# A change to a kernel

A Trainium2 kernel in Tile for eight cores. Each change is traced through the code before it is run; then its result is given, and at the end why.

## The inputs

From the reference program:

~~~python
D_MODEL = 1024
BATCH = 1
SEQ = 1024
DEPTH = 1
GRID_W = 64
CTX_LEN = 256
D_POOL = 1024
POOL_GROUPS = 4
POOL_WINDOWS = (2, 4, 8, 16)
POOL_GW = D_POOL // POOL_GROUPS
D_LRU = 1024
LRU_BLOCKS = 8
LRU_BW = D_LRU // LRU_BLOCKS
LRU_CONV_W = 4
LRU_C = 8.0
D_FF = 3 * D_MODEL
FFN_CONV_W = 3
N_MOD = 6
EPS = 1e-6
D_IN = D_POOL + 2 * D_LRU + 2 * D_MODEL
SPLITS = (D_POOL, D_POOL + D_LRU, D_POOL + 2 * D_LRU, D_POOL + 2 * D_LRU + D_MODEL)
kernel_name = 'hybrid_pool_rglru_convffn_dit_block'
_drawn_inputs = setup_float32
def setup_float32(seed: int = 0) -> dict:
    key = jax.random.key(0)
    ks = jax.random.split(key, 32)
    f32 = jnp.float32
    def nrm(k, shape, scale):
        return jax.random.normal(k, shape, f32) * scale
    p_lam = jax.random.uniform(ks[19], (DEPTH, 2, D_LRU), f32, 0.9, 0.999)
    return {
        'x': nrm(ks[0], (BATCH, SEQ, D_MODEL), 1.0),
        'c': nrm(ks[1], (BATCH, D_MODEL), 1.0),
        'ctx': nrm(ks[2], (BATCH, CTX_LEN, D_MODEL), 1.0),
        'c_ctx': nrm(ks[3], (D_MODEL,), 1.0),
        'w_mod': nrm(ks[4], (DEPTH, D_MODEL, N_MOD * D_MODEL), D_MODEL ** -0.5),
        'b_mod': nrm(ks[5], (DEPTH, N_MOD * D_MODEL), 0.01),
        'g_pre_mix': 1.0 + nrm(ks[6], (DEPTH, D_MODEL), 0.05),
        'g_post_mix': 1.0 + nrm(ks[7], (DEPTH, D_MODEL), 0.05),
        'g_pre_ffn': 1.0 + nrm(ks[8], (DEPTH, D_MODEL), 0.05),
        'g_post_ffn': 1.0 + nrm(ks[9], (DEPTH, D_MODEL), 0.05),
        'w_in': nrm(ks[10], (DEPTH, D_MODEL, D_IN), D_MODEL ** -0.5),
        'pool_w': nrm(ks[11], (DEPTH, POOL_GROUPS, POOL_GW, POOL_GW), POOL_GW ** -0.5),
        'pool_scale': 1.0 + nrm(ks[12], (DEPTH, D_POOL), 0.1),
        'lru_conv_w': nrm(ks[13], (DEPTH, LRU_CONV_W, D_LRU), LRU_CONV_W ** -0.5),
        'lru_conv_b': nrm(ks[14], (DEPTH, D_LRU), 0.01),
        'lru_wa': nrm(ks[15], (DEPTH, 2, LRU_BLOCKS, LRU_BW, LRU_BW), LRU_BW ** -0.5),
        'lru_ba': nrm(ks[16], (DEPTH, 2, D_LRU), 0.01),
        'lru_wx': nrm(ks[17], (DEPTH, 2, LRU_BLOCKS, LRU_BW, LRU_BW), LRU_BW ** -0.5),
        'lru_bx': nrm(ks[18], (DEPTH, 2, D_LRU), 0.01),
        'lru_lambda': jnp.log(p_lam) - jnp.log1p(-p_lam),
        'w_proj_pool': nrm(ks[20], (DEPTH, D_POOL, D_MODEL), D_POOL ** -0.5),
        'w_proj_lru': nrm(ks[21], (DEPTH, D_LRU, D_MODEL), D_LRU ** -0.5),
        'w_out': nrm(ks[22], (DEPTH, D_MODEL, D_MODEL), D_MODEL ** -0.5),
        'w_up': nrm(ks[23], (DEPTH, D_MODEL, 2 * D_FF), D_MODEL ** -0.5),
        'ffn_conv_w': nrm(ks[24], (DEPTH, FFN_CONV_W, FFN_CONV_W, 1, D_FF), 1.0 / FFN_CONV_W),
        'ffn_conv_b': nrm(ks[25], (DEPTH, D_FF), 0.01),
        'w_down': nrm(ks[26], (DEPTH, D_FF, D_MODEL), D_FF ** -0.5),
    }
def setup_float32(seed=0):
    import zlib
    import numpy as np
    out = dict(_drawn_inputs(seed))
    spreads = {}
    factors = {'ctx': 22.851,
     'b_mod': 3.164,
     'lru_conv_b': 6.088,
     'lru_ba': 64.0,
     'lru_bx': 39.628,
     'ffn_conv_b': 8.0}
    for name, (base, spread) in spreads.items():
        noise = np.random.default_rng([zlib.crc32(name.encode()), seed]).standard_normal(out[name].shape)
        drawn = base * np.exp(spread * noise) if base else spread * noise
        out[name] = __import__('jax').numpy.asarray(drawn.astype(out[name].dtype))
    for name, factor in factors.items():
        out[name] = (out[name] * factor).astype(out[name].dtype)
    return out
def setup_inputs():
    return {k: jnp.asarray(v).astype(jnp.bfloat16) for k, v in setup_float32(0).items()}
~~~

## The kernel

This version passes the check below. Parts that the changes do not touch are left out, as marked.

~~~python
import numpy as np
import ml_dtypes
import concourse.bass as bass
from concourse import mybir
from concourse.replica_groups import logical_to_physical_core_id, get_dma_mask_from_physical, CoreAddress
BF = mybir.dt.bfloat16
F32 = mybir.dt.float32
AF = mybir.ActivationFunctionType
OP = mybir.AluOpType
ET = mybir.EngineType
GROUPS = [list(range(8))]
ALL = ("core_a", "core_b", "hbm")
def input_shard_spec():
    return {
# ... lines 15 to 23 left out
        "ffn_conv_w": (None, None, None, None, ALL),
        "ffn_conv_b": (None, ALL),
    }
def pool_factors():
    facs = []
    for w in (2, 4, 8, 16):
# ... lines 30 to 38 left out
        rr = np.stack([r[:, 2 * t + p // 64].T for t in range(8)], axis=1)
        cc = c[:, p % 64].T
        facs.append(np.concatenate([rr.reshape(128, 128), cc], axis=1))
    return np.stack(facs).astype(np.float32)
class Arena:
    def __init__(self, pool):
        self.pool, self.taken = pool, []
    def __call__(self, name, shape, dtype, first, last):
        size = int(np.prod(shape[1:])) * (4 if dtype == F32 else 2)
        size = (size + 31) // 32 * 32
        at = 0
        live = sorted((o, o + s) for o, s, f, l in self.taken if not (l < first or f > last))
# ... lines 51 to 54 left out
        self.taken.append((at, size, first, last))
        return self.pool.tile(shape, dtype, name=name, offset=at)
    def top(self):
        return max(o + s for o, s, _, _ in self.taken)
def kernel(tc, ins, outs):
    nc = tc.nc
    out = outs[0]
    eye = np.eye(128)
    ident_d = nc.inline_tensor(np.stack([eye, -eye]).astype(ml_dtypes.bfloat16), name="ident_c")
# ... lines 64 to 70 stand in the diff
            uid[0] += 1
            n = banks * (512 if dtype == F32 else 1024)
            return pp.tile([128, n], dtype, name=f"ps{uid[0]}", offset=bank * 2048)
        def small(name, shape, dtype=F32):
            return sm.tile(shape, dtype, name=name)
        def after(inst, on):
            tc.add_manual_dep(inst.ins, on.ins.name, mybir.DependencyInfo(mybir.DependencyClass.Sync, mybir.DependencyReason.DATA),
                              reason="keep the DMA queues free for the exchange")
            return inst
        ccol = small("ccol", [128, 16], BF)
        xown = small("xown", [128, 1024], BF)
        cown = small("cown", [32, 1024], BF)
        ident2 = small("ident2", [128, 2, 128], BF)
        ident, nident = ident2[:, 0, :], ident2[:, 1, :]
        with nc.allow_non_contiguous_dma("two vectors of 1024 as columns"):
            nc.sync.dma_start(out=ccol[:, 0:8], in_=ins["c"][0].rearrange("(k p) -> p k", p=128))
            nc.sync.dma_start(out=ccol[:, 8:16], in_=ins["c_ctx"][:].rearrange("(k p) -> p k", p=128))
        nc.scalar.dma_start(out=cown[:], in_=ins["ctx"][0])
        nc.scalar.dma_start(out=xown[:], in_=ins["x"][0])
        pid = nc.sync.partition_id()
        wmod1 = A("wmod1", [128, 8, 256], BF, 0, 0)
        w_mod_v = ins["w_mod"][0].rearrange("(k p) c -> p k c", p=128)
        nc.sync.dma_start(out=wmod1[:], in_=w_mod_v[:, :, bass.ds(pid * 256, 256)])
# ... lines 94 to 96 left out
        rows = {}
        nrow = {0: 0, 1: 0}
        def vrow(eng, which, key, ap, n):
            at = nrow[which]
            rows[key] = (which, at)
            eng.dma_start(out=(st_a, st_b)[which][at:at + n, :], in_=ap)
            nrow[which] += n
        vrow(nc.sync, 0, "b_mod1", ins["b_mod"][0, bass.ds(pid * 256, 256)].rearrange("(k p) -> k p", p=128), 2)
        vrow(nc.gpsimd, 0, "g_pre_mix", ins["g_pre_mix"][0].rearrange("(k p) -> k p", p=128), 8)
        vrow(nc.gpsimd, 0, "lam", ins["lru_lambda"][0], 2)
        vrow(nc.gpsimd, 0, "conv_w", ins["lru_conv_w"][0], 4)
        vrow(nc.gpsimd, 0, "conv_b", ins["lru_conv_b"][:, :], 1)
        vrow(nc.gpsimd, 0, "ba", ins["lru_ba"][0], 2)
        vrow(nc.gpsimd, 0, "bx", ins["lru_bx"][0], 2)
        win = [A(f"win{b}", [128, 8, 128], BF, 0, 2) for b in range(3)]
        wing = A("wing", [128, 8, 256], BF, 0, 2)
        w_in_v = ins["w_in"][0].rearrange("(k p) c -> p k c", p=128)
        def load_win(b):
            return nc.sync.dma_start(out=win[b][:], in_=w_in_v[:, :, bass.ds(pid * 128 + b * 1024, 128)])
        fac = small("fac", [128, 192])
        nc.sync.dma_start(out=fac[:], in_=fac_d[bass.ds(pid // 2, 1), :, :].rearrange("g p f -> (g p) f"))
        load_win(1)
        wa = small("wa", [128, 2, 128], BF)
        wx = small("wx", [128, 2, 128], BF)
        nc.sync.dma_start(out=wa[:], in_=ins["lru_wa"][0].rearrange("s o c d -> c (s o) d"))
        nc.sync.dma_start(out=wx[:], in_=ins["lru_wx"][0].rearrange("s o c d -> c (s o) d"))
# ... lines 123 to 171 stand in the diff
                nc.tensor.matmul(pm[:, 2 * b:2 * b + 2], lhsT=wmod1[:, k, b * 128:(b + 1) * 128], rhs=csb[:, :, k],
                                 start=k == 0, stop=k == 7)
        modl1 = small("modl1", [128, 2, 2])
        nc.vector.tensor_tensor(modl1[:], pm[:, 0:4].rearrange("p (b j) -> p b j", j=2),
                                col("b_mod1", 0, 2).unsqueeze(2).to_broadcast([128, 2, 2]), OP.add)
        moda1 = small("moda1", [128, 8, 4])
        hA = [A(f"hA{i}", [128, 8, 2, 160], BF, 0, 2) for i in range(4)]
        upc = A("upc", [128, 259], BF, 1, 2)
        upx = A("upx", [128, 1027], BF, 1, 2)
        pmat = A("pmat", [128, 8, 16, 64], BF, 0, 1)
        def make_pmat(eng, t):
# ... lines 183 to 219 stand in the diff
            for q in range(n):
                d = nc.sync.dma_start(out=tile[:, q * step:(q + 1) * step], in_=src[:, q * step:(q + 1) * step])
                if len(chain) >= lag:
                    after(d, chain[-lag])
                chain.append(d)
        pw = A("pw", [128, 4, 2, 256], BF, 0, 3)
        paced(pw, ins["pool_w"][0].rearrange("g (i c) d -> c g i d", c=128), 1)
        wpp = A("wpp", [128, 8, 1024], BF, 0, 3)
# ... lines 228 to 286 stand in the diff
            if d == 0:
                parts = ((256, 0, 256), (512, 256, 512), (1024, 768, 512))
                view = p[:, 256:1536]
            else:
                parts = ((0, 256, 512), (512, 768, 512), (1024, 0, 256))
                view = p[:, 0:1280]
            for po, xo, n in parts:
                nc.tensor.matmul(p[:, po:po + n], lhsT=w[:, d, :], rhs=xc[:, xo:xo + n], start=True, stop=True)
            return view
        xcd = (xc[:, 0:1280], xc[:, 256:1536])
        a, T, a2, ti = [], [], [], []
        for d in range(2):
            a.append(A(f"a{d}", [128, 1280], F32, 1, 2))
# ... lines 300 to 380 stand in the diff
        nc.vector.tensor_tensor(send2[:], h[0][:, 256:1280], h[1][:, 0:1024], OP.add)
# ... lines 382 to 395 stand in the diff
                                 start=k == 0, stop=k == 7)
        modl2 = small("modl2", [128, 4])
        nc.vector.tensor_tensor(modl2[:], pm2[:, 0:4], col("b_mod2", 0, 4), OP.add)
        moda2 = small("moda2", [128, 8, 4])
        with tc.collective(replica_groups=GROUPS, shared_outs=[moda2[:]], sems=1) as cc:
            inc = cc.remote_dma_broadcast_einops(moda2[:], modl2[:], remote_sem=cc.sems[0], repeat="R p f -> S p R f")
# ... lines 402 to 433 stand in the diff
        def project(w, src, gate0, dst, bank):
            for half in range(2):
                p = P(bank + half)
                for j4 in range(4):
                    j = half * 4 + j4
                    for k in range(8):
                        nc.tensor.matmul(p[:, j4 * 128:(j4 + 1) * 128], lhsT=w[:, k, j * 128:(j + 1) * 128], rhs=src[:, k, :],
                                         start=k == 0, stop=k == 7)
# ... lines 442 to 453 stand in the diff
            r = small(f"r_{name}", [128, 1])
# ... lines 455 to 460 stand in the diff
            nc.vector.reciprocal(r[:], r[:])
            return r
        pmx = [P(6), P(7)]
        vg = A("vg", [128, 1024], F32, 3, 3)
# ... lines 465 to 473 stand in the diff
            nc.vector.scalar_tensor_tensor(x1[:, sl], vg[:, sl], r1[:], xown[:, sl], OP.mult, OP.add)
        r2 = part_rstd([x1[:, 0:512], x1[:, 512:1024]], 1.0 / 1024, "pre")
        nc.scalar.activation(dummy[:], eps[:], AF.Gelu_apprx_tanh)
        h2 = A("h2", [128, 1024], BF, 3, 3)
        h2T = [A(f"h2T{i}", [128, 2, 128], BF, 3, 4) for i in range(4)]
        h2A = [A(f"h2A{i}", [128, 8, 2, 128], BF, 3, 4) for i in range(4)]
        for half in range(2):
            sl = slice(half * 512, (half + 1) * 512)
            pt = P(2 + half, BF)
            nc.vector.tensor_scalar(h2[:, sl], x1[:, sl], r2[:], None, OP.mult)
            for k4 in range(4):
                k = half * 4 + k4
                nc.tensor.transpose(pt[:, k4 * 128:(k4 + 1) * 128], h2[:, k * 128:(k + 1) * 128], ident)
            for k4 in range(4):
                k = half * 4 + k4
                dst, src = h2T[k // 2][:, k % 2, :], pt[:, k4 * 128:(k4 + 1) * 128]
                if k % 2 == 0:
                    nc.vector.tensor_scalar(dst, src, sc_f[:, k:k + 1], sh2[:, k:k + 1], OP.mult, OP.add)
                else:
                    nc.scalar.activation(dst, src, AF.Identity, scale=sc_f[:, k:k + 1], bias=sh2[:, k:k + 1])
        with tc.collective(replica_groups=GROUPS, shared_outs=[t[:] for t in h2A], sems=4) as cc:
            for i in range(4):
# ... lines 496 to 505 stand in the diff
        for i in range(6):
            d = nc.sync.dma_start(out=wdn[i][:], in_=w_dn_v[:, i * 4:(i + 1) * 4, :])
            after(d, sent if i < 2 else chain[-2])
            chain.append(d)
        PE_TAPS, DVE_TAPS = (1, 4, 7), (0, 2, 3, 5, 6, 8)
        fdiag = small("fdiag", [128, 3, 3, 128], BF)
        for i, t in enumerate(PE_TAPS):
            for b in range(3):
                nc.gpsimd.tensor_scalar(fdiag[:, i, b, :], ident, col("fcw", t * 3 + b), 0.0, OP.mult, OP.add)
# ... lines 515 to 525 left out
        def up_mm(b, hh, bank):
            p = [P(bank), P(bank + 1)]
            for k in range(8):
                for half in range(2):
                    nc.tensor.matmul(p[half][:], lhsT=wup[:, k, hh, b * 128:(b + 1) * 128], rhs=h2x(k, half), start=k == 0, stop=k == 7)
            return p
        def evac_g(b, p):
            for half in range(2):
                nc.scalar.copy(gp[b][:, 1 + half * 8:9 + half * 8, 1:65], p[half][:].rearrange("p (r c) -> p r c", r=8))
        def evac_u(b, p):
            for half in range(2):
                nc.scalar.copy(us[b][:, half * 512:(half + 1) * 512], p[half][:])
        def tap(b, t, lo=0, n=16):
            return gp[b][:, lo + t // 3:lo + t // 3 + n, t % 3:t % 3 + 64]
        def conv_pe(b, bank):
            p = [P(bank), P(bank + 1)]
            for half in range(2):
                for i, t in enumerate(PE_TAPS):
                    nc.tensor.matmul(p[half][:], lhsT=fdiag[:, i, b, :], rhs=tap(b, t, half * 8, 8), start=i == 0, stop=i == 2)
            return p
        def conv_dve(b, p):
            c = cv[b % 2]
            c3 = c[:].rearrange("p (r c) -> p r c", r=16)
            for i, t in enumerate(DVE_TAPS):
                w = col("fcw", t * 3 + b)
                if i == 0:
                    for half in range(2):
                        nc.vector.scalar_tensor_tensor(c3[:, half * 8:half * 8 + 8], tap(b, t, half * 8, 8), w,
                                                       p[half][:].rearrange("p (r c) -> p r c", r=8), OP.mult, OP.add)
                else:
                    nc.vector.scalar_tensor_tensor(c3, tap(b, t), w, c3, OP.mult, OP.add)
            for half in range(2):
                sl = slice(half * 512, (half + 1) * 512)
                nc.scalar.activation(ge[b][:, sl], c[:, sl], AF.Gelu_apprx_tanh, bias=col("fcb", b))
# ... lines 560 to 562 left out
        g0 = [P(0), P(1)]
        g1 = [P(2), P(3)]
        for k in range(8):
            for b, acc in ((0, g0), (1, g1)):
                for half in range(2):
                    nc.tensor.matmul(acc[half][:], lhsT=wup[:, k, 0, b * 128:(b + 1) * 128], rhs=h2x(k, half), start=k == 0, stop=k == 7)
# ... lines 569 to 586 left out
        nc.scalar.activation(dummy[:], eps[:], AF.Sqrt)
        glu(2)
        pf = [P(4 + q) for q in range(4)]
        order = [(b, r, q) for b in range(2) for r in range(8) for q in range(4)] + [(2, r, q) for q in range(4) for r in range(8)]
        seen = [0] * 4
        for b, r, q in order:
            kt = r * 3 + b
            nc.tensor.matmul(pf[q][:, :256], lhsT=gur[b][:, r, :], rhs=wdn[kt // 4][:, kt % 4, q * 256:(q + 1) * 256],
                             start=seen[q] == 0, stop=seen[q] == 23)
# ... lines 596 to 605 stand in the diff
        with tc.collective(replica_groups=GROUPS, shared_outs=[yall[:]], sems=4) as cc:
            for arm in tc.SwitchCoreId([ET.Pool], n=128):
                rank = arm.logical % 8
                here = [logical_to_physical_core_id(arm.logical - rank + j, 0) for j in range(8)]
                masks = [get_dma_mask_from_physical(s, here[0]) for s in here]
                dst = CoreAddress.from_physical(here[0])
                for q in range(4):
                    cc.remote_dma(yall[:, q, rank, :], yb[:, q, :], remote_sem=cc.sems[q], pid=dst.pnc, routing_id=dst.rid,
                                  dma_engine_mask=masks[rank])
                if rank == 0:
                    for q in range(4):
                        cc.wait_inc(cc.sems[q], sum(bin(m).count("1") for m in masks), acquire=[yall[:, q]])
# ... lines 618 to 620 left out
~~~

## The check

Each version is built for the chip and then run in the instruction-level simulator with its race detector on. The run must end, and the outputs must be finite and agree with the reference within bounds. A version can fail by a data race, a semaphore race, a deadlock, NaN or inf, wrong values, a read of memory that it has not written, or a refusal by the build. The simulator fills memory that was never written with NaN and refuses most reads of bytes that still belong to an earlier tile. Tile gives a tile its slot at its first write; tiles of one tag take their slots in the order in which the code first writes them, while other ready work may be reordered; a deadlock over slots is found when the kernel is built. The race detector takes semaphore waits and drains, with what follows from them, as order. Queue order serves between TensorE's matmuls and transposes, except in the row-tile case below; on another engine it does not order a compute instruction's write after an earlier compute instruction's read, whatever the distance. It also counts as data races, when nothing orders them, two engines on one PSUM bank and 32-partition quadrant, reads included; two matmuls from different row tiles of one tiling mode into one bank and quadrant; and two Pool instructions in which different Q7 cores both read or both write the same 16 partitions, the cores being counted from each operand's start partition. A wait on an engine's compute instruction covers its earlier compute instructions. Most reads of SBUF or PSUM bytes last written under another tensor's name are refused, padding included.

## Change 1, to the kernel above

~~~diff
--- before.py
+++ after.py
@@ -64,7 +64,7 @@
     fac_d = nc.inline_tensor(pool_factors(), name="poolfac_c")
     with tc.sbuf_pool(name="small", bufs=1) as sm, tc.sbuf_pool(name="arena", bufs=1) as big, \
             tc.psum_pool(name="psum", bufs=1) as pp, \
-            tc.manual_schedule(engines={ET.SP, ET.Activation, ET.Pool}):
+            tc.manual_schedule():
         A = Arena(big)
         uid = [0]
         def P(bank, dtype=F32, banks=1):
@@ -123,49 +123,50 @@
         eps = small("eps", [128, 1])
         nc.vector.memset(eps[:], 1e-6)
         dummy = small("dummy", [128, 1])
-        nc.scalar.activation(dummy[:], eps[:], AF.Tanh)
-        cth = small("cth", [128, 16])
-        nc.scalar.activation(cth[:], ccol[:], AF.Tanh, scale=0.5)
         nc.scalar.activation(dummy[:], eps[:], AF.Sqrt)
-        csil = small("csil", [128, 16])
-        nc.vector.scalar_tensor_tensor(csil[:], cth[:], 1.0, ccol[:], OP.add, OP.mult)
-        csb = small("csb", [128, 2, 8], BF)
-        nc.vector.tensor_scalar(csb[:].rearrange("p a k -> p (a k)"), csil[:], 0.5, None, OP.mult)
+        vca = small("vca", [128, 21])
+        vcb = small("vcb", [128, 66])
+        def col(key, i=0, n=1):
+            which, o = rows[key]
+            return (vca, vcb)[which][:, o + i:o + i + n]
         ssq = small("ssq", [128, 2])
-        nc.vector.memset(ssq[:], 1.0)
         junk = small("junk", [128, 1024], BF)
         junka = small("junka", [128, 1024], BF)
-        nc.scalar.activation(junka[0:32, :], cown[:], AF.Square, accum_out=ssq[0:32, 1:2])
-        nc.vector.scalar_tensor_tensor(junk[:], xown[:], 1.0, xown[:], OP.mult, OP.mult, accum_out=ssq[:, 0:1])
         rstd = small("rstd", [128, 2])
-        nc.scalar.activation(rstd[:], ssq[:], AF.Sqrt, scale=1.0 / 1024, bias=eps[:])
-        nc.vector.reciprocal(rstd[:], rstd[:])
         xs = A("xs", [128, 1024], BF, 0, 0)
         cs_ = A("cs_", [32, 1024], BF, 0, 0)
         sendh = [A(f"sendh{i}", [128, 4, 160], BF, 0, 2) for i in range(2)]
+        nc.scalar.activation(junka[0:32, :], cown[:], AF.Square, accum_out=ssq[0:32, 1:2])
+        nc.vector.scalar_tensor_tensor(junk[:], xown[:], 1.0, xown[:], OP.mult, OP.mult, accum_out=ssq[:, 0:1])
+        nc.scalar.activation(rstd[:, 0:1], ssq[:, 0:1], AF.Sqrt, scale=1.0 / 1024, bias=eps[:])
+        nc.scalar.activation(rstd[0:32, 1:2], ssq[0:32, 1:2], AF.Sqrt, scale=1.0 / 1024, bias=eps[0:32, :])
+        nc.vector.reciprocal(rstd[:, 0:1], rstd[:, 0:1])
         for i in range(2):
             sl = slice(i * 512, (i + 1) * 512)
             nc.vector.tensor_scalar(xs[:, sl], xown[:, sl], rstd[:, 0:1], None, OP.mult)
-            nc.vector.tensor_scalar(cs_[:, sl], cown[:, sl], rstd[0:32, 1:2], None, OP.mult)
+        nc.vector.reciprocal(rstd[0:32, 1:2], rstd[0:32, 1:2])
+        nc.vector.tensor_scalar(cs_[:], cown[:], rstd[0:32, 1:2], None, OP.mult)
+        cth = small("cth", [128, 16])
+        nc.scalar.activation(cth[:], ccol[:], AF.Tanh, scale=0.5)
+        csil = small("csil", [128, 16])
+        csb = small("csb", [128, 2, 8], BF)
+        ptv = []
         for i in range(2):
             pt = P(3 + i, BF)
-            ptv = pt[:, 0:640].rearrange("p (k t) -> p k t", k=4)
+            ptv.append(pt[:, 0:640].rearrange("p (k t) -> p k t", k=4))
             for k in range(4):
                 kk = i * 4 + k
-                nc.tensor.transpose(ptv[:, k, 0:128], xs[:, kk * 128:(kk + 1) * 128], ident)
-                nc.tensor.transpose(ptv[:, k, 128:160], cs_[:, kk * 128:(kk + 1) * 128], ident[0:32, 0:32])
-            if i == 0:
-                nc.vector.tensor_copy(sendh[i][:], ptv)
-            else:
-                sent = nc.scalar.copy(sendh[i][:], ptv)
-        vca = small("vca", [128, 21])
-        vcb = small("vcb", [128, 66])
+                nc.tensor.transpose(ptv[i][:, k, 0:128], xs[:, kk * 128:(kk + 1) * 128], ident)
+            for k in range(4):
+                kk = i * 4 + k
+                nc.tensor.transpose(ptv[i][:, k, 128:160], cs_[:, kk * 128:(kk + 1) * 128], ident[0:32, 0:32])
+        nc.vector.tensor_copy(sendh[0][:], ptv[0])
+        sent = nc.scalar.copy(sendh[1][:], ptv[1])
+        nc.vector.scalar_tensor_tensor(csil[:], cth[:], 1.0, ccol[:], OP.add, OP.mult)
+        nc.vector.tensor_scalar(csb[:].rearrange("p a k -> p (a k)"), csil[:], 0.5, None, OP.mult)
         pva = P(1, BF)
         nc.tensor.transpose(pva[:, 0:21], st_a[:], ident[0:21, 0:21])
         nc.vector.tensor_copy(vca[:], pva[:, 0:21])
-        def col(key, i=0, n=1):
-            which, o = rows[key]
-            return (vca, vcb)[which][:, o + i:o + i + n]
         pm = P(2)
         for b in range(2):
             for k in range(8):
@@ -183,37 +184,70 @@
             eng.tensor_tensor(pmat[:, t], fac[:, 128:192].unsqueeze(1).to_broadcast([128, 16, 64]),
                               fac[:, t * 16:(t + 1) * 16].unsqueeze(2).to_broadcast([128, 16, 64]), OP.mult)
         with tc.collective(replica_groups=GROUPS, shared_outs=[moda1[:]] + [h[:] for h in hA], sems=5) as cc:
-            incs = [cc.remote_dma_broadcast_einops(moda1[:], modl1[:].rearrange("p b j -> p (b j)"), remote_sem=cc.sems[4], repeat="R p f -> S p R f")]
-            for i in range(4):
-                incs.append(cc.remote_dma_broadcast_einops(hA[i][:].rearrange("p r k t -> p r (k t)"),
-                                                           sendh[i // 2][:, (i % 2) * 2:(i % 2) * 2 + 2, :].rearrange("p k t -> p (k t)"),
-                                                           remote_sem=cc.sems[i], repeat="R p f -> S p R f"))
-            cc.wait_inc(cc.sems[4], incs[0], acquire=[moda1[:]])
+            def send_h(i):
+                return cc.remote_dma_broadcast_einops(hA[i][:].rearrange("p r k t -> p r (k t)"),
+                                                      sendh[i // 2][:, (i % 2) * 2:(i % 2) * 2 + 2, :].rearrange("p k t -> p (k t)"),
+                                                      remote_sem=cc.sems[i], repeat="R p f -> S p R f")
+            inc = send_h(0)
+            inc_m = cc.remote_dma_broadcast_einops(moda1[:], modl1[:].rearrange("p b j -> p (b j)"), remote_sem=cc.sems[4], repeat="R p f -> S p R f")
+            for i in range(1, 4):
+                send_h(i)
+            make_pmat(nc.gpsimd, 6)
+            make_pmat(nc.gpsimd, 7)
+            cc.wait_inc(cc.sems[4], inc_m, acquire=[moda1[:]])
             nc.gpsimd.memset(upc[:, 0:2], 0.0)
             nc.gpsimd.memset(upc[:, 258:259], 0.0)
             nc.gpsimd.memset(upx[:, 0:2], 0.0)
             nc.gpsimd.memset(upx[:, 1026:1027], 0.0)
-            cc.wait_inc(cc.sems[0], incs[1], acquire=[hA[0][:]])
-            make_pmat(nc.gpsimd, 7)
-            for i in range(1, 4):
-                cc.wait_inc(cc.sems[i], incs[1 + i], acquire=[hA[i][:]])
+            for i in range(4):
+                cc.wait_inc(cc.sems[i], inc, acquire=[hA[i][:]])
         mod1 = moda1[:].rearrange("p r (b j) -> p (r b) j", j=2)
+        lam = col("lam", 0, 2)
+        nlam = small("nlam", [128, 2])
+        nc.vector.tensor_scalar(nlam[:], lam, -1.0, None, OP.mult)
+        alam = small("alam", [128, 2])
+        nc.vector.tensor_tensor(alam[:], lam, nlam[:], OP.max)
+        elam = small("elam", [128, 2])
+        nc.scalar.activation(elam[:], alam[:], AF.Exp, scale=-1.0)
+        llam = small("llam", [128, 2])
+        nc.scalar.activation(llam[:], elam[:], AF.Ln, bias=1.0)
+        nc.scalar.activation(dummy[:], eps[:], AF.Tanh)
+        hba = small("hba", [128, 4])
+        nc.vector.tensor_scalar(hba[:], col("ba", 0, 4), 0.5, None, OP.mult)
+        cdiag = small("cdiag", [128, 4, 128], BF)
+        for k in range(4):
+            nc.vector.tensor_scalar(cdiag[:, k, :], ident, col("conv_w", k), None, OP.mult)
+        for t in range(3):
+            make_pmat(nc.vector, t)
+        spl = small("spl", [128, 2])
+        nc.vector.scalar_tensor_tensor(spl[:], nlam[:], 0.0, llam[:], OP.max, OP.add)
+        cs = small("cs", [128, 2])
+        nc.vector.tensor_scalar(cs[:], spl[:], -4.0, None, OP.mult)
+        ncs = small("ncs", [128, 2])
+        nc.vector.tensor_scalar(ncs[:], spl[:], 4.0, None, OP.mult)
         sc_x = small("sc_x", [128, 8])
         sc_c = small("sc_c", [128, 8])
         nc.vector.scalar_tensor_tensor(sc_x[:], mod1[:, 8:16, 0], 1.0, col("g_pre_mix", 0, 8), OP.add, OP.mult)
         nc.vector.scalar_tensor_tensor(sc_c[:], mod1[:, 8:16, 1], 1.0, col("g_pre_mix", 0, 8), OP.add, OP.mult)
         shb = small("shb", [128, 8, 2], BF)
         nc.vector.tensor_copy(shb[:], mod1[:, 0:8, :])
+        def bc(v):
+            return v.unsqueeze(2).to_broadcast([128, 8, 128])
+        w1x = A("w1x", [128, 8, 128], BF, 0, 2)
+        w1c = A("w1c", [128, 8, 128], BF, 0, 2)
+        nc.vector.tensor_tensor(w1x[:], win[1][:], bc(sc_x[:]), OP.mult)
+        nc.vector.tensor_tensor(w1c[:], win[1][:], bc(sc_c[:]), OP.mult)
+        pb = P(2)
+        for k in range(8):
+            nc.tensor.matmul(pb[:, 0:2], lhsT=win[1][:, k, :], rhs=shb[:, k, :], start=k == 0, stop=k == 7)
+        b1 = small("b1", [128, 2])
+        nc.vector.tensor_copy(b1[:], pb[:, 0:2])
+        for t in range(3, 5):
+            make_pmat(nc.vector, t)
         after(load_win(0), sent)
         nc.sync.dma_start(out=wing[:], in_=w_in_v[:, :, bass.ds(pid * 256 + 3072, 256)])
         load_win(2)
         vrow(nc.sync, 1, "b_mod2", ins["b_mod"][0, bass.ds(pid * 512 + 2048, 512)].rearrange("(k p) -> k p", p=128), 4)
-        vrow(nc.gpsimd, 1, "pool_scale", ins["pool_scale"][0].rearrange("(k p) -> k p", p=128), 8)
-        vrow(nc.gpsimd, 1, "g_post_mix", ins["g_post_mix"][0].rearrange("(k p) -> k p", p=128), 8)
-        vrow(nc.gpsimd, 1, "g_pre_ffn", ins["g_pre_ffn"][0].rearrange("(k p) -> k p", p=128), 8)
-        vrow(nc.gpsimd, 1, "g_post_ffn", ins["g_post_ffn"][0].rearrange("(k p) -> k p", p=128), 8)
-        vrow(nc.gpsimd, 1, "fcw", ins["ffn_conv_w"][0].rearrange("a b o (k p) -> (a b o k) p", p=128), 27)
-        vrow(nc.gpsimd, 1, "fcb", ins["ffn_conv_b"][0].rearrange("(k p) -> k p", p=128), 3)
         chain = []
         def paced(tile, src, n, lag=3):
             step = tile.shape[1] // n
@@ -228,59 +262,26 @@
         wpl = A("wpl", [128, 8, 1024], BF, 0, 3)
         for w, key in ((wpp, "w_proj_pool"), (wpl, "w_proj_lru")):
             paced(w, ins[key][0].rearrange("(k p) c -> p k c", p=128), 4)
-        lam = col("lam", 0, 2)
-        nlam = small("nlam", [128, 2])
-        nc.vector.tensor_scalar(nlam[:], lam, -1.0, None, OP.mult)
-        alam = small("alam", [128, 2])
-        nc.vector.tensor_tensor(alam[:], lam, nlam[:], OP.max)
-        elam = small("elam", [128, 2])
-        nc.scalar.activation(elam[:], alam[:], AF.Exp, scale=-1.0)
-        llam = small("llam", [128, 2])
-        nc.scalar.activation(llam[:], elam[:], AF.Ln, bias=1.0)
-        nc.scalar.activation(dummy[:], eps[:], AF.Tanh)
-        spl = small("spl", [128, 2])
-        nc.vector.scalar_tensor_tensor(spl[:], nlam[:], 0.0, llam[:], OP.max, OP.add)
-        cs = small("cs", [128, 2])
-        nc.vector.tensor_scalar(cs[:], spl[:], -4.0, None, OP.mult)
-        ncs = small("ncs", [128, 2])
-        nc.vector.tensor_scalar(ncs[:], spl[:], 4.0, None, OP.mult)
-        hba = small("hba", [128, 4])
-        nc.vector.tensor_scalar(hba[:], col("ba", 0, 4), 0.5, None, OP.mult)
-        cdiag = small("cdiag", [128, 4, 128], BF)
-        for k in range(4):
-            nc.vector.tensor_scalar(cdiag[:, k, :], ident, col("conv_w", k), None, OP.mult)
-        def bc(v):
-            return v.unsqueeze(2).to_broadcast([128, 8, 128])
-        w1x = A("w1x", [128, 8, 128], BF, 0, 2)
-        w1c = A("w1c", [128, 8, 128], BF, 0, 2)
-        nc.vector.tensor_tensor(w1x[:], win[1][:], bc(sc_x[:]), OP.mult)
-        nc.vector.tensor_tensor(w1c[:], win[1][:], bc(sc_c[:]), OP.mult)
-        pb = P(2)
-        for k in range(8):
-            nc.tensor.matmul(pb[:, 0:2], lhsT=win[1][:, k, :], rhs=shb[:, k, :], start=k == 0, stop=k == 7)
-        b1 = small("b1", [128, 2])
-        nc.vector.tensor_copy(b1[:], pb[:, 0:2])
         def hx(k, half):
             return hA[k // 2][:, half * 4:half * 4 + 4, k % 2, 0:128]
         pu = [P(5), P(6), P(7)]
         for k in range(8):
+            for half in range(2):
+                nc.tensor.matmul(pu[1 + half][:], lhsT=w1x[:, k, :], rhs=hx(k, half), start=k == 0, stop=k == 7)
             nc.tensor.matmul(pu[0][:, :256], lhsT=w1c[:, k, :], rhs=hA[k // 2][:, :, k % 2, 128:160], start=k == 0, stop=k == 7)
-            for half in range(2):
-                nc.tensor.matmul(pu[1 + half][:], lhsT=w1x[:, k, :], rhs=hx(k, half), start=k == 0, stop=k == 7)
         nc.scalar.activation(upx[:, 2:514], pu[1][:], AF.Identity, bias=b1[:, 0:1])
+        nc.vector.tensor_scalar(upx[:, 514:1026], pu[2][:], b1[:, 0:1], None, OP.add)
         nc.vector.tensor_scalar(upc[:, 2:258], pu[0][:, :256], b1[:, 1:2], None, OP.add)
-        nc.vector.tensor_scalar(upx[:, 514:1026], pu[2][:], b1[:, 0:1], None, OP.add)
         xc = A("xc", [128, 1536], BF, 1, 2)
-        pcv = P(0, banks=3)
-        for k in range(4):
-            nc.tensor.matmul(pcv[:, 512:1024], lhsT=cdiag[:, k, :], rhs=upx[:, k:k + 512], start=k == 0, stop=k == 3)
-        nc.vector.tensor_scalar(xc[:, 256:768], pcv[:, 512:1024], col("conv_b"), None, OP.add)
-        for k in range(4):
-            nc.tensor.matmul(pcv[:, 256:512], lhsT=cdiag[:, k, :], rhs=upc[:, k:k + 256], start=k == 0, stop=k == 3)
-        nc.vector.tensor_scalar(xc[:, 0:256], pcv[:, 256:512], col("conv_b"), None, OP.add)
-        for k in range(4):
-            nc.tensor.matmul(pcv[:, 1024:1536], lhsT=cdiag[:, k, :], rhs=upx[:, 512 + k:1024 + k], start=k == 0, stop=k == 3)
-        nc.scalar.activation(xc[:, 768:1280], pcv[:, 1024:1536], AF.Identity, bias=col("conv_b"))
+        pcv = [P(0), P(1), P(2)]
+        for p, o, n, src in ((pcv[2], 768, 512, lambda k: upx[:, 512 + k:1024 + k]), (pcv[1], 256, 512, lambda k: upx[:, k:k + 512]),
+                             (pcv[0], 0, 256, lambda k: upc[:, k:k + 256])):
+            for k in range(4):
+                nc.tensor.matmul(p[:, :n], lhsT=cdiag[:, k, :], rhs=src(k), start=k == 0, stop=k == 3)
+            if o == 256:
+                nc.scalar.activation(xc[:, o:o + n], p[:, :n], AF.Identity, bias=col("conv_b"))
+            else:
+                nc.vector.tensor_scalar(xc[:, o:o + n], p[:, :n], col("conv_b"), None, OP.add)
         nc.gpsimd.tensor_copy(xc[:, 1280:1536], xc[:, 0:256])
         def gate(w, d, bank):
             p = P(bank, banks=3)
@@ -300,81 +301,88 @@
             T.append(A(f"T{d}", [128, 1280], BF, 1, 2))
             a2.append(A(f"a2{d}", [128, 1280], BF, 1, 2))
             ti.append(A(f"ti{d}", [128, 1280], BF, 1, 2))
-        tr = [A("tr", [128, 1280], F32, 1, 2)] * 2
-        def rgate(d, bank):
-            nc.scalar.activation(tr[d][:], gate(wa, d, bank), AF.Tanh, scale=0.5, bias=hba[:, d:d + 1])
+        tr = [A(f"tr{d}", [128, 1280], F32, 1, 2) for d in range(2)]
+        for d in range(2):
+            nc.scalar.activation(tr[d][:], gate(wa, d, 3 - 3 * d), AF.Tanh, scale=0.5, bias=hba[:, d:d + 1])
             nc.scalar.activation(a[d][:], tr[d][:], AF.Exp, scale=cs[:, d:d + 1], bias=cs[:, d:d + 1])
+        for d in range(2):
             nc.scalar.activation(T[d][:], tr[d][:], AF.Tanh, scale=ncs[:, d:d + 1], bias=ncs[:, d:d + 1])
-            nc.gpsimd.tensor_tensor(a2[d][:], a[d][:], a[d][:], OP.mult)
-            nc.vector.scalar_tensor_tensor(a2[d][:], a2[d][:], 1.0, T[d][:], OP.add, OP.mult)
-        def igate(d, bank):
-            nc.scalar.activation(ti[d][:], gate(wx, d, bank), AF.Tanh, scale=0.5, bias=hba[:, 2 + d:3 + d])
-            nc.vector.tensor_scalar(ti[d][:], ti[d][:], 1.0, None, OP.add)
-            nc.vector.tensor_tensor(ti[d][:], ti[d][:], xcd[d], OP.mult)
-        rgate(0, 3)
-        igate(0, 0)
-        rgate(1, 3)
-        igate(1, 0)
-        for d in range(2):
-            nc.scalar.activation(T[d][:], a2[d][:], AF.Sqrt, scale=0.25)
-        nc.scalar.activation(dummy[:], eps[:], AF.Gelu_apprx_tanh)
-        h = T
-        nc.vector.tensor_tensor(ti[0][:], ti[0][:], T[0][:], OP.mult)
-        nc.vector.tensor_tensor_scan(h[0][:], a[0][:], ti[0][:], 0.0, OP.mult, OP.add)
-        nc.vector.tensor_tensor(ti[1][:], ti[1][:], T[1][:], OP.mult)
-        nc.vector.tensor_tensor_scan(h[1][:, ::-1], a[1][:, ::-1], ti[1][:, ::-1], 0.0, OP.mult, OP.add)
-        for t in range(7):
-            make_pmat(nc.vector, t)
-        w0x = win[0]
-        nc.vector.tensor_tensor(w0x[:], win[0][:], bc(sc_x[:]), OP.mult)
+        pb2 = P(6)
+        for b in range(3):
+            for k in range(8):
+                lhsT = wing[:, k, b * 128:(b + 1) * 128] if b < 2 else win[2][:, k, :]
+                nc.tensor.matmul(pb2[:, b:b + 1], lhsT=lhsT, rhs=shb[:, k, 0:1], start=k == 0, stop=k == 7)
+        nc.vector.tensor_tensor(win[0][:], win[0][:], bc(sc_x[:]), OP.mult)
+        bg = small("bg", [128, 3])
+        nc.vector.tensor_scalar(bg[:, 0:2], pb2[:, 0:2], 0.5, None, OP.mult)
+        nc.vector.tensor_copy(bg[:, 2:3], pb2[:, 2:3])
+        nc.gpsimd.tensor_tensor(wing[:, :, 128:256], wing[:, :, 128:256], bc(sc_x[:]), OP.mult)
+        make_pmat(nc.vector, 5)
+        nc.vector.tensor_tensor(win[2][:], win[2][:], bc(sc_x[:]), OP.mult)
         up = A("up", [128, 8, 128], BF, 1, 1)
         for half in range(2):
-            p = P(6 + half)
+            p = P(7 - half)
             for t in range(4):
                 tt = half * 4 + t
                 for k in range(8):
                     nc.tensor.matmul(p[:, t * 128:(t + 1) * 128], lhsT=hA[k // 2][:, tt, k % 2, 0:128],
-                                     rhs=w0x[:, k, :], start=k == 0, stop=k == 7)
+                                     rhs=win[0][:, k, :], start=k == 0, stop=k == 7)
             nc.vector.tensor_copy(up[:, half * 4:(half + 1) * 4, :].rearrange("p t c -> p (t c)"), p[:])
+            nc.scalar.activation(ti[half][:], gate(wx, half, 3 - 3 * half), AF.Tanh, scale=0.5, bias=hba[:, 2 + half:3 + half])
+        for d in range(2):
+            nc.gpsimd.tensor_tensor(a2[d][:], a[d][:], a[d][:], OP.mult)
+        nc.vector.tensor_tensor(wing[:, :, 0:128], wing[:, :, 0:128], bc(sc_x[:]), OP.mult)
+        nc.vector.scalar_tensor_tensor(a2[0][:], a2[0][:], 1.0, T[0][:], OP.add, OP.mult)
         send0 = A("send0", [128, 8, 128], BF, 1, 2)
         for half in range(2):
-            p = P(6 + half)
+            p = P(7 - half)
             for t in range(8):
                 nc.tensor.matmul(p[:], lhsT=up[:, t, :], rhs=pmat[:, t, half * 8:half * 8 + 8, :], start=t == 0, stop=False)
             for t in range(4):
                 nc.tensor.matmul(p[:, t * 128:(t + 1) * 128], lhsT=up[:, half * 4 + t, :], rhs=nident, start=False, stop=t == 3)
             nc.vector.tensor_copy(send0[:, half * 4:(half + 1) * 4, :], p[:].rearrange("p (s t) -> p s t", s=4))
+            if half == 0:
+                nc.vector.tensor_scalar(ti[0][:], ti[0][:], 1.0, None, OP.add)
+                nc.vector.scalar_tensor_tensor(a2[1][:], a2[1][:], 1.0, T[1][:], OP.add, OP.mult)
+        nc.vector.tensor_tensor(ti[0][:], ti[0][:], xcd[0], OP.mult)
+        for d in range(2):
+            nc.scalar.activation(T[d][:], a2[d][:], AF.Sqrt, scale=0.25)
+        nc.scalar.activation(dummy[:], eps[:], AF.Gelu_apprx_tanh)
+        nc.vector.tensor_scalar(ti[1][:], ti[1][:], 1.0, None, OP.add)
+        nc.vector.tensor_tensor(ti[1][:], ti[1][:], xcd[1], OP.mult)
         recv0 = A("recv0", [128, 8, 128], BF, 1, 3)
         def a2a(dst, src, f):
             with tc.collective(replica_groups=GROUPS, shared_outs=[dst[:]], sems=1) as cc:
                 inc = cc.remote_dma_broadcast_einops(dst[:].rearrange(f), src, remote_sem=cc.sems[0], rearrange="R p S f -> S p R f")
                 cc.wait_inc(cc.sems[0], inc, acquire=[dst[:]])
         a2a(recv0, send0[:], "p r t -> p r t")
-        wgx, w2x = wing, win[2]
-        pb2 = P(5)
-        for b in range(3):
-            for k in range(8):
-                lhsT = wing[:, k, b * 128:(b + 1) * 128] if b < 2 else win[2][:, k, :]
-                nc.tensor.matmul(pb2[:, b:b + 1], lhsT=lhsT, rhs=shb[:, k, 0:1], start=k == 0, stop=k == 7)
-        for b in range(2):
-            nc.vector.tensor_tensor(wgx[:, :, b * 128:(b + 1) * 128], wing[:, :, b * 128:(b + 1) * 128], bc(sc_x[:]), OP.mult)
-        nc.vector.tensor_tensor(w2x[:], win[2][:], bc(sc_x[:]), OP.mult)
-        bg = small("bg", [128, 3])
-        nc.vector.tensor_scalar(bg[:, 0:2], pb2[:, 0:2], 0.5, None, OP.mult)
-        nc.vector.tensor_copy(bg[:, 2:3], pb2[:, 2:3])
+        h = T
+        nc.vector.tensor_tensor(ti[0][:], ti[0][:], T[0][:], OP.mult)
+        nc.vector.tensor_tensor_scan(h[0][:], a[0][:], ti[0][:], 0.0, OP.mult, OP.add)
+        nc.vector.tensor_tensor(ti[1][:], ti[1][:], T[1][:], OP.mult)
+        nc.vector.tensor_tensor_scan(h[1][:, ::-1], a[1][:, ::-1], ti[1][:, ::-1], 0.0, OP.mult, OP.add)
+        wmod2 = A("wmod2", [128, 8, 512], BF, 2, 3)
+        paced(wmod2, w_mod_v[:, :, bass.ds(pid * 512 + 2048, 512)], 2)
+        wout = A("wout", [128, 8, 1024], BF, 2, 3)
+        w_out_v = ins["w_out"][0].rearrange("(k p) c -> p k c", p=128)
+        paced(wout[:, 0:4], w_out_v[:, 0:4], 2)
         send1 = A("send1", [128, 8, 2, 128], BF, 1, 2)
         gl = A("gl", [128, 1024], BF, 1, 2)
-        for b in (2, 0, 1):
-            for half in range(2):
-                p = P(6 + half)
+        for b, bank in ((2, 3), (0, 0), (1, 6)):
+            for half in range(2):
+                p = P(bank + half)
                 for k in range(8):
-                    lhsT = wgx[:, k, b * 128:(b + 1) * 128] if b < 2 else w2x[:, k, :]
+                    lhsT = wing[:, k, b * 128:(b + 1) * 128] if b < 2 else win[2][:, k, :]
                     nc.tensor.matmul(p[:], lhsT=lhsT, rhs=hx(k, half), start=k == 0, stop=k == 7)
                 if b == 2:
                     nc.scalar.activation(gl[:, half * 512:(half + 1) * 512], p[:], AF.Gelu_apprx_tanh, bias=bg[:, 2:3])
                 else:
                     nc.scalar.activation(send1[:, half * 4:(half + 1) * 4, b, :], p[:].rearrange("p (s t) -> p s t", s=4), AF.Tanh,
                                          scale=0.5, bias=bg[:, b:b + 1])
+        for key, n in (("pool_scale", 8), ("g_post_mix", 8), ("g_pre_ffn", 8), ("g_post_ffn", 8)):
+            vrow(nc.gpsimd, 1, key, ins[key][0].rearrange("(k p) -> k p", p=128), n)
+        vrow(nc.gpsimd, 1, "fcw", ins["ffn_conv_w"][0].rearrange("a b o (k p) -> (a b o k) p", p=128), 27)
+        vrow(nc.gpsimd, 1, "fcb", ins["ffn_conv_b"][0].rearrange("(k p) -> k p", p=128), 3)
         recv1 = A("recv1", [128, 8, 2, 128], BF, 1, 3)
         a2a(recv1, send1[:].rearrange("p s b t -> p s (b t)"), "p r b t -> p r (b t)")
         send2 = A("send2", [128, 1024], BF, 1, 2)
@@ -382,14 +390,16 @@
         sent = nc.vector.tensor_tensor(send2[:], send2[:], gl[:], OP.mult)
         recv2 = A("recv2", [128, 8, 128], BF, 1, 3)
         a2a(recv2, send2[:].rearrange("p (s t) -> p s t", s=8), "p r t -> p r t")
-        wout = A("wout", [128, 8, 1024], BF, 2, 3)
-        wmod2 = A("wmod2", [128, 8, 512], BF, 2, 3)
-        after(nc.sync.dma_start(out=wmod2[:], in_=w_mod_v[:, :, bass.ds(pid * 512 + 2048, 512)]), sent)
-        paced(wout, ins["w_out"][0].rearrange("(k p) c -> p k c", p=128), 4)
+        for q in range(2):
+            after(nc.sync.dma_start(out=wout[:, 4 + q * 2:6 + q * 2], in_=w_out_v[:, 4 + q * 2:6 + q * 2]), sent)
+        wup = A("wup", [128, 8, 2, 384], BF, 3, 4)
+        w_up_v = ins["w_up"][0].rearrange("(k p) c -> p k c", p=128)
+        for hh in range(2):
+            nc.sync.dma_start(out=wup[:, :, hh, :], in_=w_up_v[:, :, bass.ds(pid * 384 + hh * 3072, 384)])
         pvb = P(5, BF)
         nc.tensor.transpose(pvb[:, 0:66], st_b[:], ident[0:66, 0:66])
         nc.vector.tensor_copy(vcb[:], pvb[:, 0:66])
-        pm2 = P(5)
+        pm2 = P(2)
         for b in range(4):
             for k in range(8):
                 nc.tensor.matmul(pm2[:, b:b + 1], lhsT=wmod2[:, k, b * 128:(b + 1) * 128], rhs=csb[:, 0, k:k + 1],
@@ -402,32 +412,17 @@
             cc.wait_inc(cc.sems[0], inc, acquire=[moda2[:]])
         mod2 = moda2[:].rearrange("p r b -> p (r b)")
         ga1, sh2, sc2, ga2 = (mod2[:, i * 8:(i + 1) * 8] for i in range(4))
-        sc_f = small("sc_f", [128, 8])
-        gp1 = small("gp1", [128, 8], BF)
-        gp2 = small("gp2", [128, 8], BF)
-        nc.vector.scalar_tensor_tensor(sc_f[:], sc2, 1.0, col("g_pre_ffn", 0, 8), OP.add, OP.mult)
-        nc.vector.scalar_tensor_tensor(gp1[:], ga1, 0.5, col("g_post_mix", 0, 8), OP.mult, OP.mult)
-        nc.vector.tensor_tensor(gp2[:], ga2, col("g_post_ffn", 0, 8), OP.mult)
-        grow = []
-        for gi, g in enumerate((gp1, gp2)):
-            gr = small(f"grow{gi}", [128, 1024], BF)
-            for half in range(2):
-                p = P(4 + half)
-                for k in range(4):
-                    kk = half * 4 + k
-                    nc.tensor.matmul(p[:, k * 128:(k + 1) * 128], lhsT=g[:, kk:kk + 1].to_broadcast([128, 128]), rhs=ident, start=True, stop=True)
-                nc.scalar.copy(gr[:, half * 512:(half + 1) * 512], p[:])
-            grow.append(gr)
         ypT = A("ypT", [128, 8, 128], BF, 3, 3)
         for half in range(2):
-            p = P(half)
+            p = P(5 - half)
             for j4 in range(4):
                 j = half * 4 + j4
                 for i in range(2):
                     nc.tensor.matmul(p[:, j4 * 128:(j4 + 1) * 128], lhsT=pw[:, j // 2, i, (j % 2) * 128:(j % 2 + 1) * 128],
                                      rhs=recv0[:, 2 * (j // 2) + i, :], start=i == 0, stop=i == 1)
-            nc.vector.tensor_tensor(ypT[:, half * 4:half * 4 + 4, :], p[:].rearrange("p (j t) -> p j t", j=4),
-                                    col("pool_scale", half * 4, 4).unsqueeze(2).to_broadcast([128, 4, 128]), OP.mult)
+            for j4 in range(4):
+                j = half * 4 + j4
+                nc.scalar.activation(ypT[:, j, :], p[:, j4 * 128:(j4 + 1) * 128], AF.Copy, scale=col("pool_scale", j))
         m1 = [A(f"m1{h}", [128, 4, 128], BF, 3, 3) for h in range(2)]
         m2 = [A(f"m2{h}", [128, 4, 128], BF, 3, 3) for h in range(2)]
         mT = [A(f"mT{h}", [128, 4, 128], BF, 3, 3) for h in range(2)]
@@ -442,12 +437,27 @@
                 r = gate0 + half * 2
                 nc.vector.scalar_tensor_tensor(dst[half][:], recv1[:, r:r + 2, :, :].rearrange("p r b t -> p (r b) t"), 1.0,
                                                p[:].rearrange("p (j t) -> p j t", j=4), OP.add, OP.mult)
+                if dst is m2:
+                    nc.vector.tensor_tensor(mT[half][:], m1[half][:], m2[half][:], OP.add)
         project(wpp, ypT, 0, m1, 2)
         project(wpl, recv2, 4, m2, 0)
-        for half in range(2):
-            nc.vector.tensor_tensor(mT[half][:], m1[half][:], m2[half][:], OP.add)
         nc.scalar.activation(dummy[:], eps[:], AF.Sqrt)
-        def part_rstd(parts, scale, name):
+        sc_f = small("sc_f", [128, 8])
+        gp1 = small("gp1", [128, 8], BF)
+        gp2 = small("gp2", [128, 8], BF)
+        nc.vector.scalar_tensor_tensor(gp1[:], ga1, 0.5, col("g_post_mix", 0, 8), OP.mult, OP.mult)
+        nc.vector.tensor_tensor(gp2[:], ga2, col("g_post_ffn", 0, 8), OP.mult)
+        nc.vector.scalar_tensor_tensor(sc_f[:], sc2, 1.0, col("g_pre_ffn", 0, 8), OP.add, OP.mult)
+        grow = [small(f"grow{gi}", [128, 1024], BF) for gi in range(2)]
+        def gain_row(gi, bank):
+            for half in range(2):
+                p = P(bank + half)
+                for k in range(4):
+                    kk = half * 4 + k
+                    nc.tensor.matmul(p[:, k * 128:(k + 1) * 128], lhsT=(gp1, gp2)[gi][:, kk:kk + 1].to_broadcast([128, 128]), rhs=ident, start=True, stop=True)
+                nc.scalar.copy(grow[gi][:, half * 512:(half + 1) * 512], p[:])
+        gain_row(0, 2)
+        def part_rstd(parts, scale, name, beside=None):
             n = len(parts)
             sq = small(f"sq_{name}", [128, n])
             bs = small(f"bs_{name}", [128, n])
@@ -455,6 +465,8 @@
             for i, part in enumerate(parts):
                 w = part.shape[-1]
                 nc.scalar.activation(junka[:, i * w:(i + 1) * w], part, AF.Square, accum_out=sq[:, i:i + 1])
+                if beside:
+                    beside(i)
                 if i < n - 1:
                     nc.vector.scalar_tensor_tensor(bs[:, i:i + 1], sq[:, i:i + 1], scale, eps[:] if i == 0 else bs[:, i - 1:i], OP.mult, OP.add)
             nc.scalar.activation(r[:], sq[:, n - 1:n], AF.Sqrt, scale=scale, bias=bs[:, n - 2:n - 1])
@@ -465,9 +477,9 @@
         for half in range(2):
             for k in range(8):
                 nc.tensor.matmul(pmx[half][:], lhsT=mT[k // 4][:, k % 4, :], rhs=wout[:, k, half * 512:(half + 1) * 512], start=k == 0, stop=k == 7)
-            sl = slice(half * 512, (half + 1) * 512)
-            nc.vector.tensor_tensor(vg[:, sl], pmx[half][:], grow[0][:, sl], OP.mult)
-        r1 = part_rstd([p[:] for p in pmx], 1.0 / 4096, "mix")
+        gain_row(1, 4)
+        r1 = part_rstd([p[:] for p in pmx], 1.0 / 4096, "mix",
+                       lambda i: nc.vector.tensor_tensor(vg[:, i * 512:i * 512 + 512], pmx[i][:], grow[0][:, i * 512:i * 512 + 512], OP.mult))
         x1 = A("x1", [128, 1024], F32, 3, 5)
         for half in range(2):
             sl = slice(half * 512, (half + 1) * 512)
@@ -496,10 +508,6 @@
                 inc = cc.remote_dma_broadcast_einops(h2A[i][:].rearrange("p r k t -> p r (k t)"), h2T[i][:].rearrange("p k t -> p (k t)"),
                                                      remote_sem=cc.sems[i], repeat="R p f -> S p R f")
                 cc.wait_inc(cc.sems[i], inc, acquire=[h2A[i][:]])
-        wup = A("wup", [128, 8, 2, 384], BF, 3, 4)
-        w_up_v = ins["w_up"][0].rearrange("(k p) c -> p k c", p=128)
-        for hh in range(2):
-            nc.sync.dma_start(out=wup[:, :, hh, :], in_=w_up_v[:, :, bass.ds(pid * 384 + hh * 3072, 384)])
         sent = nc.scalar.copy(dummy[:], h2T[3][:, 1, 0:1])
         wdn = [A(f"wdn{i}", [128, 4, 1024], BF, 3, 5) for i in range(6)]
         w_dn_v = ins["w_down"][0].rearrange("(k p) c -> p k c", p=128)
@@ -596,10 +604,8 @@
             seen[q] += 1
         vg2 = A("vg2", [128, 1024], F32, 5, 5)
         yb = A("yb", [128, 4, 256], BF, 5, 5)
-        for q in range(4):
-            sl = slice(q * 256, (q + 1) * 256)
-            nc.vector.tensor_tensor(vg2[:, sl], pf[q][:, :256], grow[1][:, sl], OP.mult)
-        r3 = part_rstd([p[:, :256] for p in pf], 1.0 / 1024, "ffn")
+        r3 = part_rstd([p[:, :256] for p in pf], 1.0 / 1024, "ffn",
+                       lambda i: nc.vector.tensor_tensor(vg2[:, i * 256:i * 256 + 256], pf[i][:, :256], grow[1][:, i * 256:i * 256 + 256], OP.mult))
         for q in range(4):
             sl = slice(q * 256, (q + 1) * 256)
             nc.vector.scalar_tensor_tensor(yb[:, q, :], vg2[:, sl], r3[:], x1[:, sl], OP.mult, OP.add)
~~~

### Trace

**Step 1. Hunks in order.**
- `tc.manual_schedule()` drops its engine list.
- Prologue: `ssq` memset and one joint `rstd` replaced by per-column operations; `col`, `vca`, `vcb` defined earlier; transposes regrouped in banks 3 and 4.
- First collective: `hA[0]` sent before `moda1`; `make_pmat` 6 and 7 on Pool; one `inc` for four waits.
- LRU constants, `w1x`, `w1c`, `pb` (bank 2) moved up; `pmat` 0 to 4 on VectorE; six `vrow` loads move later.
- `pu` order changed; `pcv` becomes banks 0, 1, 2.
- `tr` becomes two tiles; gates on banks 3 and 0; `pb2` to bank 6; scaling in place; a `wing` half on Pool; projections on banks 3, 0, 6.
- `wmod2`, `wout`, `wup` loaded earlier; `pm2` to bank 2; `ypT` by ScalarE from banks 5, 4.
- `gain_row`; `part_rstd` gains `beside`.

**Step 2. Does code order close a cycle?** With no engine list, the plain reading is code order on every engine. Each data dependence points to an earlier line, so a cycle needs a tile whose range is rewritten before its last access in the code. The places are PSUM banks and arena ranges; steps 5 and 9 walk them.

**Step 3. Is an unwritten part of `ssq` or `rstd` read?** The memset is gone. `accum_out=ssq[0:32, 1:2]` writes 32 rows, and `accum_out=ssq[:, 0:1]` writes 128. The readers are `ssq[:, 0:1]` and `ssq[0:32, 1:2]`, with `bias=eps[0:32, :]`. Both reciprocals touch exactly the written areas; `xs` takes column 0 and `cs_` takes `rstd[0:32, 1:2]`. Rows 32 to 127 of column 1 have no reader. `csb` is written before the `pm` matmuls; `vca` is written before `modl1`, its first reader through `col`.

**Step 4. The first collective.** Pool issues `send_h(0)`, `moda1`, then `send_h(1..3)`. `sendh[0]` and `modl1` come from earlier lines, so no trigger waits on a later Pool instruction. `sems[4]` is waited with `inc_m`, and `sems[0..3]` with `inc`. Is one `inc` valid for four? Each send has 2×160 columns and the same repeat on its own semaphore, so the increments match. `pmat` slices: 6, 7 on Pool; 0–2, 3–4, 5 on VectorE. All eight are written before the `send0` matmuls.

**Step 5. PSUM reuse.**
- Bank 2: `pm` (read by `modl1`), `pb` (read into `b1`), `pcv[2]` (read into `xc`), gates at 0–2, `pm2`, `project` bank 2, `gain_row(0, 2)`, `pt`. Each read stands before the next first write.
- Banks 3–5, up to `pt`: `ptv` copies come first; bank 5's `pu[0]` is read into `upc`; then gate `wa` 0, gate `wx` 0, projection b=2 on 3 and 4, `pvb` on 5, `ypT` on 5 then 4, half 1 of `project(wpp, ...)` and of `gain_row(0, 2)` on 3, `gain_row(1, 4)`, half 1 of `pt` on 3.
- Banks 6, 7: `pu[1]`, `pu[2]`; `pb2` on 6, read into `bg`; `up` half 0 on 7, half 1 on 6; `send0` on 7 then 6; projection b=1; `pmx`.

None of the tiles listed here is touched after its successor's first write. `pb2` opens three groups in one bank, but each closes at k=7 before the next starts, so the PSUM page's warning that a second `first_mm` breaks an open group is not met.

**Step 6. `beside`: two engines read one bank.** ScalarE squares `pmx[i]`, and VectorE multiplies the same `pmx[i]`, likewise `pf[i]`. The Trainium skill's PSUM page counts read with read as a collision. Both accesses are of one tile, and Tile serializes same-bank accesses by two engines within a tensor. `bs` is produced after `sq` and read as bias after that. `grow[0]` is filled by `gain_row(0, 2)` before `vg`, and `grow[1]` long before `vg2`.

**Step 7. LRU algebra and in-place updates.** `T` is read in both `a2` instructions (the second in half 0 of `send0`) before `Sqrt` rewrites it. `ti[0]` gets +1, times `xcd[0]`, times `T[0]`, then the scan; `ti[1]` likewise. `h = T` is written by the scan after the product read it. The gate bias `hba[:, 2 + half]` matches `d = half`. `win[2]` and `wing` are scaled after the `pb2` matmuls read them unscaled, and `win[0]` before `up`; these write-after-reads are on tracked tiles. The Pool multiply of `wing[:, :, 128:256]` has both operands in SBUF at partition 0, so each core keeps its own partitions.

**Step 8. Moved rows and loads.** `st_b`: 4 + 32 + 27 + 3 = 66, all issued before `pvb`. `wout` gets 0:4 from `paced` (step 2), then 4:6 and 6:8. `wmod2` is loaded in two steps of 4. The slices passed to `paced` carry `.shape`. `ypT` uses `AF.Copy` with a [128,1] fp32 scale, a pointer operand that the ScalarE page admits, and each of the 8 columns is written. `mT[half]` is formed only when `dst is m2`, after `m1[half]`.

**Step 9. Arena.** The fitting lines are left out; plain first fit is assumed. `wmod2` takes the hole of `pmat` at 41472, whose last reader is the `send0` matmul, earlier in the code. `wout` then goes at 140800–157184. `wup` falls at 0–12288, over `wmod1`, `upc`, `upx`, `win` and part of `wing`, all last read before its load. Four `wdn` fit from 98816, and two stand at 171520–187904. The same fit for the old order puts `wout` in the hole, `wmod2` at 150016 and the last `wdn` up to 190976. So the second `tr` (5120 bytes) does not raise the top. With about 20 KB of small tiles the sum is near 208200 of about 212,800 bytes, and the passing version under the same model needs more.

**Step 10. Remaining exchanges.** `a2a` for `recv0`, `recv1`, `recv2` keeps one order on all cores. The `vrow` loads on Pool stand between the first two and wait on nothing remote. SP holding `wup` back delays none of the Pool triggers for `recv0`, `recv1` and `recv2`.

**Step 11. Forecast.** No fault was met. The riskiest new access is the early `wup` load over phase 0–2 buffers; the projection loop `for b, bank in ((2, 3), (0, 0), (1, 6))`, the last reader of `win` and `wing`, stands before it and closes it. The residual risk lies in the unseen arena lines and the builder's view of full manual order. A pass is expected.

Verdict before the run: it passes the check (chance of passing: 82 in 100).

### Result

The version passed the check.

## Why change 1 passed

A near version deadlocked:

~~~text
concourse.bass_interp.DeadlockException: Deadlock detected!
Tile wmod2_300 (needed by I-301, InstDMACopy from kernel.py::255) is waiting for a slot of tag 'offset=41472 bytes=8192 bufs=1 align_bytes=32' of pool 'arena' (bufs=1); live tiles on the bytes of that tag's free slots: pmat_216.
If tiles on the same bytes must be live at the same time, give one of them other bytes, for example with offset= or a larger ring window.
Core 0, ins I-302, InstDMACopy from kernel.py::255 deadlocked waiting for instruction I-301, InstDMACopy from kernel.py::255 to start in instruction I-302
[cut]
~~~

From that version to this one:

~~~diff
--- before.py
+++ after.py
@@ -263,9 +263,4 @@
         for w, key in ((wpp, "w_proj_pool"), (wpl, "w_proj_lru")):
             paced(w, ins[key][0].rearrange("(k p) c -> p k c", p=128), 4)
-        wmod2 = A("wmod2", [128, 8, 512], BF, 2, 3)
-        paced(wmod2, w_mod_v[:, :, bass.ds(pid * 512 + 2048, 512)], 2)
-        wout = A("wout", [128, 8, 1024], BF, 2, 3)
-        w_out_v = ins["w_out"][0].rearrange("(k p) c -> p k c", p=128)
-        paced(wout[:, 0:4], w_out_v[:, 0:4], 2)
         def hx(k, half):
             return hA[k // 2][:, half * 4:half * 4 + 4, k % 2, 0:128]
@@ -367,4 +362,9 @@
         nc.vector.tensor_tensor(ti[1][:], ti[1][:], T[1][:], OP.mult)
         nc.vector.tensor_tensor_scan(h[1][:, ::-1], a[1][:, ::-1], ti[1][:, ::-1], 0.0, OP.mult, OP.add)
+        wmod2 = A("wmod2", [128, 8, 512], BF, 2, 3)
+        paced(wmod2, w_mod_v[:, :, bass.ds(pid * 512 + 2048, 512)], 2)
+        wout = A("wout", [128, 8, 1024], BF, 2, 3)
+        w_out_v = ins["w_out"][0].rearrange("(k p) c -> p k c", p=128)
+        paced(wout[:, 0:4], w_out_v[:, 0:4], 2)
         send1 = A("send1", [128, 8, 2, 128], BF, 1, 2)
         gl = A("gl", [128, 1024], BF, 1, 2)
~~~

The weak point is the reuse of `pmat`'s bytes. `pmat` is declared for phases 0 to 1 and `wmod2` for 2 to 3, so the arena may give both offset 41472; the near version's message prints that offset for `wmod2`, with `pmat_216` live on its bytes.

The phase numbers order nothing: Tile gives a tile its slot at its first write. With `tc.manual_schedule()` listing no engines, code order appears to hold for all of them. The near version issued `paced(wmod2, ...)` right after the `wpl` loads, before `make_pmat(nc.vector, 5)` and before the `send0` matmuls that read `pmat[:, t, ...]`. `pmat` could not be released first, so I-301 waited for its slot, and I-302, from the same line, for I-301. No printed SP load after I-301 feeds `pmat`, so the cycle likely lies in that code-order issue; the message does not show its other half.

Here both declarations and their loads follow the scan of `h[1]`, past every `pmat` access. The earlier kernel loaded `wmod2` and `wout` after the `recv2` exchange, also past them.

The deciding rule, a slot taken at first write, is the check's; the overlap is the message's.

On a chip. No chip run of this version is shown, and a pass in the simulator leaves that open.

The trace in hindsight. The sentence in step 9, "`wmod2` takes the hole of `pmat` at 41472, whose last reader is the `send0` matmul, earlier in the code", bears on it; the near run confirms the offset and the overlap.

Step 9 is false at "the last `wdn` up to 190976": under its own first fit the old order puts `wup` at 94720–107008, three `wdn` at 107008–131584 and three at 158208–182784. So "does not raise the top" and "the passing version under the same model needs more" do not follow: through `wdn`, 187904 is 5120 above 182784. Fit lines and later tiles are left out; the build settles space for this version.

Step 11 ranks `wup` riskiest, though its own `wmod2` reuse was the nearer break. Step 2's code-order reading was a guess; the near run supports it.

To carry over. When a load is moved earlier in a fully manual schedule, find the tile that held its bytes and check that the tile's last reader stands before the load in code order; declared phase numbers do not enforce it.
